# A change to a kernel

A Trainium2 kernel in Tile. Each change is traced through the code before it is run; then its result is given, and at the end why.

## The inputs

From the reference program:

~~~python
D_MODEL = 1024
BATCH = 1
SEQ = 256
DEPTH = 1
ATTN_HEADS = 16
HEAD_DIM = 64
ATTN_WIDTH = ATTN_HEADS * HEAD_DIM
DILATED_PATTERNS = ((128, 1), (512, 4), (2048, 16))
SSD_HEADS = 16
SSD_HEAD_DIM = 64
SSD_WIDTH = SSD_HEADS * SSD_HEAD_DIM
SSD_GROUPS = 2
SSD_HEADS_PER_GROUP = SSD_HEADS // SSD_GROUPS
SSD_STATE = 128
SSD_CHUNK = 128
CONV_WIDTH = 5
XBC_WIDTH = SSD_WIDTH + 2 * SSD_GROUPS * SSD_STATE
MIX_WIDTH = ATTN_WIDTH + SSD_WIDTH
IN_PROJ_WIDTH = 3 * ATTN_WIDTH + SSD_WIDTH + XBC_WIDTH + 2 * SSD_HEADS
N_EXPERTS = 32
TOP_K = 4
EXPERT_FF = 1024
SWIGLU_ALPHA = 1.702
SWIGLU_LIMIT = 7.0
RMS_EPS = 1e-6
N_MOD = 6
kernel_name = 'hybrid_dilated_attn_ssd_moe_block'
~~~

The reference program's inputs, by name, type and shape:

~~~text
x: float32 [1, 256, 1024]
c: float32 [1, 1024]
w_ada: float32 [1, 1024, 6144]
b_ada: float32 [1, 6144]
g_pre_mix: float32 [1, 1024]
g_post_mix: float32 [1, 1024]
w_in: float32 [1, 1024, 5664]
conv_w: float32 [1, 5, 1536]
conv_b: float32 [1, 1536]
dt_bias: float32 [1, 2, 16]
a_log: float32 [1, 2, 16]
d_skip: float32 [1, 16]
g_ssd_norm: float32 [1, 1024]
w_out: float32 [1, 2048, 1024]
g_pre_ffn: float32 [1, 1024]
g_post_ffn: float32 [1, 1024]
w_router: float32 [1, 1024, 32]
b_router: float32 [1, 32]
w_gate_up: float32 [1, 32, 1024, 2048]
b_gate_up: float32 [1, 32, 2048]
w_down: float32 [1, 32, 1024, 1024]
b_down: float32 [1, 32, 1024]
~~~

## The kernel

This version passes the check below. Parts that the changes do not touch are left out, as marked.

~~~python
from contextlib import ExitStack
import numpy as np
import concourse.bass as bass
import concourse.tile as tile
from concourse import mybir
from concourse._compat import with_exitstack
F32 = mybir.dt.float32
F32R = mybir.dt.float32r
BF16 = mybir.dt.bfloat16
I32 = mybir.dt.int32
AF = mybir.ActivationFunctionType
OP = mybir.AluOpType
ET = mybir.EngineType
PSUM = bass.MemoryType.PSUM
P = 128
S = 256
D = 1024
KD = D // P
NE = 32
FF = 1024
HEADS = 16
C = 64
NBLK = S // C
# ... lines 24 to 34 stand in the diff
    p = np.arange(P)
# ... lines 36 to 46 stand in the diff
        e3=(row % 32 == np.arange(NE)[None, :]) & (row < 96),
        blk=row // 32 == np.arange(4)[None, :],
        dist=dist, lnc=np.where(count > 0, np.log(np.maximum(count, 1)), NEG))
    def pack(names):
        return np.ascontiguousarray(np.concatenate([t[n] for n in names], axis=1).astype(np.float32))
    return pack(KEEP), pack(KEEPB), pack(MIXC)
def views(t, sizes):
    o, got = 0, {}
    for n, w in sizes.items():
        got[n] = t[:, o:o + w]
# ... lines 57 to 59 left out
def tile_hybrid_block(
    ctx: ExitStack,
    tc: tile.TileContext,
    x, c, w_ada, b_ada, g_pre_mix, g_post_mix, w_in, conv_w, conv_b, dt_bias, a_log,
    d_skip, g_ssd_norm, w_out, g_pre_ffn, g_post_ffn, w_router, b_router,
    w_gate_up, b_gate_up, w_down, b_down, keep, keepb, mixc, out,
    dbg=None,
):
    nc = tc.nc
    pe, act, dve, pool, sp = nc.tensor, nc.scalar, nc.vector, nc.gpsimd, nc.sync
    ctx.enter_context(tc.manual_schedule())
    out_rows = out[0]
    def tap(name, ap):
        if dbg is not None and name in dbg:
            act.dma_start(dbg[name], ap)
    loads = []
# ... lines 76 to 93 stand in the diff
    W_MOE = len(loads)
    for e in range(NE):
        for k in range(KD):
            add_k(w_gate_up[0, e], k, 1, 0, 2 * FF)
        for k in range(0, KD, 2):
            add_k(w_down[0, e], k, 2, 0, D)
    free, wt, wpool = [], {}, {}
    ring = {"next": 0, "done": 0}
    def consumed(n):
        while ring["done"] < n:
            free.append(wpool[ring["done"]])
            ring["done"] += 1
        while free and ring["next"] < len(loads):
            i, pl = ring["next"], free.pop(0)
            shape, src = loads[i]
            t = pl.tile([P, SLOT], F32, name=f"w{i}", tag="w")
            sp.dma_start(t.rearrange("p (k n) -> p k n", k=shape[1]), src.rearrange("(k p) n -> p k n", p=P))
            wt[i], wpool[i] = t, pl
            ring["next"] += 1
    wa = ctx.enter_context(tc.tile_pool(name="wa", bufs=RING_A, side="right"))
    pers = ctx.enter_context(tc.tile_pool(name="pers", bufs=1))
    free.extend([wa] * RING_A)
# ... lines 116 to 133 stand in the diff
    dve.memset(ones_b, 1.0)
    def rstd_of(dst, ssum):
        dve.tensor_scalar(dst, ssum, 1.0 / D, EPS, op0=OP.mult, op1=OP.add)
        pool.tensor_tensor(out=dst, in0=dst, in1=nhalf, op=OP.pow)
    lg = pers.tile([P, 2, NE], F32, name="lg")
    mask = pers.tile([P, 2, NE], F32, name="mask")
    mask_b = pers.tile([P, 2, NE], BF16, name="mask_b")
    top = pers.tile([P, 2, 8], F32, name="top")
    mix_pools = ExitStack()
    mx = mix_pools.enter_context(tc.tile_pool(name="mx", bufs=1))
    mp = mix_pools.enter_context(tc.tile_pool(name="mp", bufs=1, space=PSUM))
    def ps(tag, bufs):
        return mp.tile([P, 512], F32, name="ps_" + tag, tag=tag, bufs=bufs)
    def big(name):
        return mx.tile([P, 1040], F32, name=name, tag="big", bufs=5)
    def blk(tag):
        return mx.tile([P, S], F32, name="blk_" + tag, tag="blk_" + tag, bufs=KD)
    mcx = mx.tile([P, 768], F32, name="mcx")
    dist, lnc = mcx[:, 0:384], mcx[:, 384:768]
# ... lines 153 to 159 stand in the diff
    part_pools = ExitStack()
    wp = part_pools.enter_context(tc.tile_pool(name="wp", bufs=1))
    in_pools = ExitStack()
    mi = in_pools.enter_context(tc.tile_pool(name="mi", bufs=1))
    hh_ = mi.tile([P, KD, S], F32, name="hh")
    hl_ = mi.tile([P, KD, S], F32, name="hl")
    hh, hl = hh_.bitcast(F32R), hl_.bitcast(F32R)
    cvb = mi.tile([P, 4, S], F32, name="cvb")
    cbm = mi.tile([P, 2, 512], F32, name="cbm")
    mct = mi.tile([P, 384], F32, name="mct")
    le_ones, ones_ge, le_f, ge_f = mct[:, 0:256], mct[:, 128:384], mct[:, 0:128], mct[:, 256:384]
    vec = cvb[:, 0, :].rearrange("p (a n) -> p a n", a=2)
    dtc = mi.tile([P, 4], F32, name="dtc")
    dsk = mx.tile([P, 8], F32, name="dsk")
    wdt = cvb[:, 1, :].rearrange("p (k n) -> p k n", k=KD)
    act.dma_start(xt, x[0].rearrange("(t p) d -> p t d", p=P))
    vo = {}
# ... lines 177 to 209 stand in the diff
    for t in range(2):
        dve.tensor_scalar(xn[:, t, :], xt[:, t, :], tiny[:, 2 + t:3 + t], None, op0=OP.mult)
# ... lines 212 to 228 stand in the diff
            while bg_list:
                try:
                    next(bg_list[0])
                    break
                except StopIteration:
                    bg_list.pop(0)
            else:
# ... lines 236 to 262 stand in the diff
    dve.tensor_sub(wd[1].bitcast(F32R).rearrange("p (k r n) -> p k r n", k=KD, r=4), dt_b,
                   wd[0].rearrange("p (k r n) -> p k r n", k=KD, r=4))
    wdr = [w.bitcast(F32R).rearrange("p (k m) -> p k m", k=KD) for w in wd]
    ptx = [ps("bc", 2), ps("bc", 2), ps("pj", 3), ps("pj", 3)]
    for k in range(KD):
# ... lines 268 to 275 stand in the diff
        src = ptx[k // 2][:, (k % 2) * 256:(k % 2) * 256 + 256]
        full = big("hfull")[:, 0:S]
# ... lines 278 to 283 stand in the diff
        act.activation(hi.bitcast(F32R), src, AF.Copy)
        (dve, pool)[a].tensor_sub(lo.bitcast(F32R), src, hi)
        if a:
            consumed(i + 1)
        return hi.bitcast(F32R), lo.bitcast(F32R)
    def mm3(out_ap, a, b, first, last):
        (ah, al), (bh_, bl) = a, b
        for i, (u, v) in enumerate(((ah, bh_), (ah, bl), (al, bh_))):
            pe.matmul(out_ap, u, v, start=first and i == 0, stop=last and i == 2, skip_group_check=True)
    def unit(pj, h, hi, lo, tokens):
        hi3, lo3 = [w.rearrange("p (k n) -> p k n", k=4) for w in (hi, lo)]
        for kk in range(4):
            k = 4 * h + kk
            for i in range(2):
                cs = slice(128 * i, 128 * i + 128)
                a, b = (hi3[:, kk, cs], lo3[:, kk, cs]), (hh[:, k, :], hl[:, k, :])
                if tokens:
                    a, b = (hh[:, k, cs], hl[:, k, cs]), (hi3[:, kk, :], lo3[:, kk, :])
                mm3(pj[:, 256 * i:256 * i + 256], a, b, k == 0 and i == 0, k == KD - 1)
    halo = big("halo").rearrange("p (i n) -> p i n", i=4)
    pool.memset(halo[:, :, 0:2], 0.0)
    pool.memset(halo[:, :, S + 2:S + 4], 0.0)
    def conv_in(pj, n):
        xr = halo[:, 2 * (n % 2):2 * (n % 2) + 2, :]
        act.activation(xr[:, :, 2:S + 2], pj.rearrange("p (i s) -> p i s", i=2), AF.Copy)
        return xr
    def conv_taps(xr, chs):
# ... lines 311 to 317 stand in the diff
        for t in range(1, 5):
            for i in range(2):
# ... lines 320 to 326 stand in the diff
            parts[m] = split(W_IN[order[m // 2]], m % 2)
    ahead(0)
    pdt = ps("pj", 3)
    for k in range(KD):
        mm3(pdt[:, 0:S], (wdr[0][:, k], wdr[1][:, k]),
            (hh[:, k, :], hl[:, k, :]), k == 0, k == KD - 1)
    def softplus_dt():
        u, a_, s_, s2, pp, dd = [flat_v[0:64, S * i:S * i + S] for i in range(6)]
        dve.tensor_scalar(u, pdt[0:64, 0:S], dtc[0:64, 0:1], None, op0=OP.add)
        dve.scalar_tensor_tensor(a_, u, -1.0, u, op0=OP.mult, op1=OP.max)
        act.activation(dtc[32:64, 2:3], dtc[32:64, 1:2], AF.Exp)
        act.activation(a_, a_, AF.Exp, scale=-1.0)
        dve.tensor_scalar(dtc[32:64, 3:4], dtc[32:64, 2:3], -1.0, None, op0=OP.mult)
        dve.tensor_scalar(s2, a_, 2.0, None, op0=OP.add)
# ... lines 341 to 343 left out
        dve.tensor_scalar(pp, s2, 1.0 / 13, None, op0=OP.mult)
        for dgr in (11, 9, 7, 5, 3):
            dve.scalar_tensor_tensor(pp, pp, 1.0 / dgr, s2, op0=OP.add, op1=OP.mult)
        dve.scalar_tensor_tensor(pp, pp, 1.0, s_, op0=OP.add, op1=OP.mult)
        dve.tensor_scalar(u, u, 0.0, None, op0=OP.max)
        dve.scalar_tensor_tensor(pp, pp, 2.0, u, op0=OP.mult, op1=OP.add)
        dve.tensor_scalar(dd, pp, dtc[0:64, 3:4], None, op0=OP.mult)
        return dd
    ddt = mi.tile([P, 2, 96], F32, name="ddt")
    at3 = mi.tile([P, S], BF16, name="at3")
# ... lines 354 to 356 left out
    def cumulate(dd):
        pt = ps("t", 2)
# ... lines 359 to 367 left out
        for i, (t, o, tab, lo, hi) in enumerate(seq):
# ... lines 369 to 400 left out
    BLK = ((0, 256, 0, 0, 0), (256, 128, 1, 0, 128), (384, 128, 0, 1, 0), (512, 256, 1, 1, 0))
    mt = {}
    def ssd_decay(h):
        pb = [ps("bc", 2), ps("bc", 2)]
        for dr in range(2):
# ... lines 406 to 408 left out
            lo = 128 if dr == 0 else 0
            d0 = 0 if dr == 0 else 128
            pe.matmul(pb[dr][:, 0:256], sel_h, at3, start=True, stop=False, skip_group_check=True)
            pe.matmul(pb[dr][:, d0:d0 + 128], kbv["ident"], tab, start=False, stop=True, skip_group_check=True)
            pe.matmul(pb[dr][:, 256:384], sel_h, at3[:, lo:lo + 128], start=True, stop=False, skip_group_check=True)
            pe.matmul(pb[dr][:, 256:384], kbv["ident"], tab, start=False, stop=True, skip_group_check=True)
        ee = big("ee")
        for o, n, t, dr, lo in BLK:
            src = 0 if n == 256 else 256
            act.activation(ee[:, o:o + n], pb[dr][:, src:src + n], AF.Exp, bias=natok[:, t, h + 16 * dr:h + 16 * dr + 1])
        for o, n, t, dr, lo in BLK:
            dve.scalar_tensor_tensor(ee[:, o:o + n], ee[:, o:o + n], ddt[:, t, 16 * dr + h:16 * dr + h + 1],
                                     cbm[:, h // 8, 256 * t + lo:256 * t + lo + n], op0=OP.mult, op1=OP.mult)
        mt[h] = ee
    ysqs, zp, ap = {}, {}, {}
    def ssd_out(j):
        py = ps("t", 2)
        ms = [mt.pop(2 * j), mt.pop(2 * j + 1)]
        for i, b in enumerate((0, 3, 1, 2)):
            o, n, t, dr, lo = BLK[b]
            for q in range(2):
                hd = 2 * j + q
                pe.matmul(py[64 * q:64 * q + 64, lo:lo + n], xtk[:, t, 64 * hd:64 * hd + 64], ms[q][:, o:o + n],
                          start=(i == 0), stop=(i >= 2), tile_position=(0, 64 * q), skip_group_check=True)
        t1 = mx.tile([P, S], F32, name="yt", tag="yt", bufs=2)
        dve.scalar_tensor_tensor(t1, cvx[j], dsk[:, j:j + 1], py[:, 0:S], op0=OP.mult, op1=OP.add)
        dve.tensor_mul(t1, t1, zT[j])
        ysq = mx.tile([P, S], F32, name="ysq", tag="yt", bufs=2)
        act.activation(ysq, t1, AF.Square, scale=0.5)
        zh, zl = blk("z"), blk("c")
        act.activation(zh.bitcast(F32R), t1, AF.Copy, scale=ghalf[:, j:j + 1])
# ... lines 440 to 451 stand in the diff
                xs_tok(t, hf)
            yield
        for j in range(9):
            if j < 8:
                ssd_decay(2 * j)
                yield
                ssd_decay(2 * j + 1)
            if j > 0:
                ysqs[j - 1] = ssd_out(j - 1)
# ... lines 461 to 466 left out
    def att_scores(j):
        pair = [ps("bc", 2), ps("bc", 2)]
        for t in range(2):
            for q in range(2):
                lo = 64 * q
                pe.matmul(pair[q][:, 256 * t:256 * t + 256], qT[j][lo:lo + 64, 128 * t:128 * t + 128],
                          kT[j][lo:lo + 64, :], start=True, stop=True)
        pr = []
        scs = big("sc")
        for q in range(2):
            h = 2 * j + q
            tb = mx.tile([P, 384], F32, name="tb", tag="tb", bufs=2)
            dve.scalar_tensor_tensor(tb, dist, -slopes[h], lnc, op0=OP.mult, op1=OP.add)
            sc = scs[:, 512 * q:512 * q + 512].rearrange("p (t k) -> p t k", t=2)
            st = mx.tile([P, 8], F32, name="st", tag="st", bufs=4)
# ... lines 482 to 487 left out
            for t in range(2):
                act.activation(sc[:, t, :], sc[:, t, :], AF.Exp, bias=st[:, 2 + t:3 + t],
                               accum_out=st[:, 4 + t:5 + t])
# ... lines 491 to 537 left out
    def evac(n, pj):
        c0 = order[n]
        v3 = pj.rearrange("p (i s) -> p i s", i=2)
        if c0 >= 4096:
# ... lines 542 to 544 left out
            cc = conv_taps(xr, (ch, ch + 1))
# ... lines 546 to 569 left out
        else:
            j = c0 // 128
            for i in range(2):
                qT[j + i] = blk("q")
                dve.tensor_scalar(qT[j + i], v3[:, i], 0.125, None, op0=OP.mult)
            yield
    after = {}
# ... lines 577 to 580 left out
    for n, c0 in enumerate(order):
        if n == 2:
            bg_list.append(cumulate(dd))
# ... lines 584 to 586 left out
        if n == 7:
            bg_list.append(ssd_bg())
        if n == 14:
            bg_list.append(att_bg())
        pj = ps("pj", 3)
        for h in range(2):
            hi, lo = parts.pop(2 * n + h)
            follow(n - 2 if h else n - 1)
            ahead(2 * n + h + 2)
            if n == 0 and h == 0:
                dd = softplus_dt()
            unit(pj, h, hi, lo, 2048 <= c0 < 3072)
# ... lines 599 to 655 stand in the diff
    while bg_list:
# ... lines 657 to 671 stand in the diff
    def norm_of(o, t):
        dve.tensor_add(tiny[:, o + 4 + t:o + 5 + t], tiny[:, o + 2 * t:o + 1 + 2 * t], tiny[:, o + 1 + 2 * t:o + 2 + 2 * t])
        rstd_of(tiny[:, o + 4 + t:o + 5 + t], tiny[:, o + 4 + t:o + 5 + t])
        return tiny[:, o + 4 + t:o + 5 + t]
    junk = vt[:, 0, 0:512]
    rs2 = []
    def residual(t, acc):
# ... lines 679 to 707 stand in the diff
        dve.match_replace(out=mask[:, t, :], in_to_replace=top[:, t, :], in_values=lg[:, t, :], imm_value=-3.0e38)
        dve.tensor_tensor(mask[:, t, :], mask[:, t, :], lg[:, t, :], op=OP.not_equal)
        dve.tensor_copy(mask_b[:, t, :], mask[:, t, :])
# ... lines 711 to 721 stand in the diff
    mix_pools.close()
    wc = ctx.enter_context(tc.tile_pool(name="wc", bufs=RING_C, side="right"))
    free.extend([wc] * RING_C)
    consumed(0)
    mo = ctx.enter_context(tc.tile_pool(name="mo", bufs=1))
    mq = ctx.enter_context(tc.tile_pool(name="mq", bufs=1, space=PSUM))
    def pq(tag, bufs):
        return mq.tile([P, 512], F32, name="pq_" + tag, tag=tag, bufs=bufs)
    rank = mo.tile([P, 2, NE], F32, name="rank")
    cnt = mo.tile([1, NE], I32, name="cnt")
    prk = pq("m", 2).rearrange("p (a n) -> p a n", n=NE)
# ... lines 733 to 737 left out
    dve.scalar_tensor_tensor(rank, mask, -FAR, prk[:, 0:2, :], op0=OP.mult, op1=OP.add)
    def gather(e0, n, lo, cs, tag):
        sel = mo.tile([P, 2, n, cs], F32, name="sel", tag="sel", bufs=2)
        for i in range(n):
            for t in range(2):
                dve.tensor_scalar(sel[:, t, i, :], slots[:, lo:lo + cs], rank[:, t, e0 + i:e0 + i + 1], rs2[t],
                                  op0=OP.is_equal, op1=OP.mult)
        w = n * cs
        xg = mo.tile([P, KD, w], F32, name="xg", tag=tag, bufs=2 if tag == "xg" else 1)
        kn = min(KD, 512 // w)
        for q in range(KD // kn):
            p = pq("m", 2)
            for i in range(kn):
                k = q * kn + i
                for t in range(2):
                    pe.matmul(p[:, w * i:w * i + w], res[:, t, k * 128:(k + 1) * 128],
                              sel[:, t].rearrange("p n c -> p (n c)"), start=(t == 0), stop=(t == 1))
            for i in range(kn):
# ... lines 756 to 767 stand in the diff
    for t in range(2):
        dve.tensor_scalar(st2[:, t, 0:1], top[:, t, 0:1], -1.0, None, op0=OP.mult)
        act.activation(comb[:, t, :], lg[:, t, :], AF.Exp, bias=st2[:, t, 0:1])
        dve.scalar_tensor_tensor(comb[:, t, :], comb[:, t, :], 1.0, mask[:, t, :], op0=OP.mult, op1=OP.mult,
                                 accum_out=st2[:, t, 1:2])
    dve.reciprocal(st2[:, :, 2], st2[:, :, 1])
    for t in range(2):
        dve.tensor_scalar(comb[:, t, :], comb[:, t, :], st2[:, t, 2:3], None, op0=OP.mult)
    tap("comb", comb)
    bd = mo.tile([NE, D], F32, name="bd", tag="xg", bufs=2)
    act.dma_start(bd, b_down[0])
    oacc = [[mq.tile([P, 512], F32, name=f"o{t}{hf}", tag=f"o{2 * t + hf}") for hf in range(2)] for t in range(2)]
    def start_out():
        combT = mo.tile([NE, S], F32, name="combT", tag="sg")
        p = pq("m", 2)
        for t in range(2):
            pe.transpose(p[0:NE, 128 * t:128 * t + 128], comb[:, t, :], ident)
        act.activation(combT, p[0:NE, 0:S], AF.Copy)
        for t in range(2):
            for hf in range(2):
                pe.matmul(oacc[t][hf], combT[:, 128 * t:128 * t + 128], bd[:, 512 * hf:512 * hf + 512],
                          start=True, stop=False, skip_group_check=True)
    def gate_up(e, xg, c0, cs):
        pg, pu = pq("g", 1), pq("u", 1)
        nt, w = P // cs, FF // (P // cs)
        for k in range(KD):
            wk = wt[W_MOE + 12 * e + k]
            for dst, off in ((pg, 0), (pu, FF)):
                for q in range(nt):
                    o = off + w * q
                    pe.matmul(dst[cs * q:cs * q + cs, 0:w], xg[:, k, c0:c0 + cs], wk[:, o:o + w],
                              start=(k == 0), stop=False, tile_position=(0, cs * q), skip_group_check=True)
        for i in range(3):
            for dst, off in ((pg, 0), (pu, FF)):
                for q in range(nt):
                    b, o = divmod(off + w * q, 512)
                    pe.matmul(dst[cs * q:cs * q + cs, 0:w],
                              kbv["ident"][:, 32 * b + e:32 * b + e + 1].to_broadcast([P, cs]), bias3[:, i, o:o + w],
                              start=False, stop=(i == 2), tile_position=(0, cs * q), skip_group_check=True)
        return pg[:, 0:w], pu[:, 0:w]
    def glu(pg, pu, u, cs):
        w = FF // (P // cs)
        g = mo.tile([P, 512], F32, name="g", tag="g")[:, 0:w]
        s = mo.tile([P, 512], F32, name="sg", tag="sg")[:, 0:w]
        u = u[:, 0:w]
        dve.tensor_scalar(g, pg, 7.0, None, op0=OP.min)
        act.activation(s, g, AF.Sigmoid, scale=1.702)
        dve.tensor_scalar(u, pu, 7.0, -7.0, op0=OP.min, op1=OP.max)
        dve.scalar_tensor_tensor(u, u, 1.0, g, op0=OP.add, op1=OP.mult)
        dve.tensor_mul(u, u, s)
    def down_scatter(e, u, lo, cs):
# ... lines 819 to 836 left out
        else:
            for q in range(nt):
                if q % 2:
                    act.activation(sT[:, q], p[:, 0:S], AF.Copy, scale=kv["blk"][:, q:q + 1])
                else:
                    dve.tensor_scalar(sT[:, q], p[:, 0:S], kv["blk"][:, q:q + 1], None, op0=OP.mult)
        py = pq("g", 1)
        for k in range(KD):
            wk = wt[W_MOE + 12 * e + 8 + k // 2]
            for q in range(nt):
                o = 1024 * (k % 2) + w * q
                pe.matmul(py[cs * q:cs * q + cs, 0:w], a4[:, k % nj, k // nj, :], wk[:, o:o + w],
                          start=(k == 0), stop=(k == KD - 1), tile_position=(0, cs * q), skip_group_check=True)
        y = mo.tile([P, 512], F32, name="y", tag="y")
        dve.tensor_copy(y[:, 0:w], py[:, 0:w])
        for t in range(2):
            for q in range(nt):
                hf, o = divmod(w * q, 512)
                ts_ = slice(128 * t, 128 * t + 128)
                if nt == 2:
                    pe.matmul(oacc[t][hf], sT[64 * q:64 * q + 64, 0, ts_], y[64 * q:64 * q + 64, :],
                              start=False, stop=False, tile_position=(64 * q, 0), skip_group_check=True)
                else:
                    pe.matmul(oacc[t][hf][:, o:o + w], sT[:, q, ts_], y[:, 0:w], start=False, stop=False,
                              skip_group_check=True)
    engines = [ET.PE, ET.Activation, ET.DVE]
    def either(n, lim, f):
        with tc.If(n > lim) as big_one:
            f(64)
        with big_one.Else():
            f(32)
    MORE = ((64, 32), (96, 64), (160, 64), (224, 32))
    def more(n, f):
        with tc.If(n > C):
            for i, (lo, cs) in enumerate(MORE):
# ... lines 872 to 897 stand in the diff
            act.activation(jk, oacc[t][hf], AF.Square, accum_out=tiny[:, 4 + 2 * t + hf:5 + 2 * t + hf])
        rs = norm_of(4, t)
        for hf, sl in enumerate(halves):
            fo = mo.tile([P, 512], F32, name="fo", tag="gu"[hf])
            dve.scalar_tensor_tensor(fo, oacc[t][hf], rs, gbf[:, sl], op0=OP.mult, op1=OP.mult)
            dve.tensor_add(res[:, t, sl], fo, res[:, t, sl])
            sp.dma_start(out_rows[128 * t:128 * t + 128, sl], res[:, t, sl])
_INS = ['x', 'c', 'w_ada', 'b_ada', 'g_pre_mix', 'g_post_mix', 'w_in', 'conv_w', 'conv_b', 'dt_bias', 'a_log',
        'd_skip', 'g_ssd_norm', 'w_out', 'g_pre_ffn', 'g_post_ffn', 'w_router', 'b_router',
        'w_gate_up', 'b_gate_up', 'w_down', 'b_down']
_OUTS = [((1, 256, 1024), 'float32')]
def kernel(**inputs):
# ... lines 910 to 914 left out
    inputs = dict(inputs)
    inputs['keep'], inputs['keepb'], inputs['mixc'] = make_consts()
    nc = _bacc.Bacc("TRN2", target_bir_lowering=False, num_devices=1)
    arrays, args = {}, []
    for name in _INS + ['keep', 'keepb', 'mixc']:
        a = _np.ascontiguousarray(inputs[name])
        arrays[f"in_{name}_dram"] = a
        args.append(nc.dram_tensor(f"in_{name}_dram", a.shape, _mybir.dt.from_np(a.dtype), kind="ExternalInput").ap())
    for i, (shape, dtype) in enumerate(_OUTS):
        dt = _mybir.dt.from_np(_np.dtype(dtype))
        args.append(nc.dram_tensor(f"out_{i}_dram", shape, dt, kind="ExternalOutput").ap())
# ... lines 926 to 930 left out
~~~

## The check

Each version is built for the chip and then run in the instruction-level simulator with its race detector on. The run must end, and the outputs must be finite and agree with the reference within bounds. A version can fail by a data race, a semaphore race, a deadlock, NaN or inf, wrong values, a read of memory that it has not written, or a refusal by the build. The simulator fills memory that was never written with NaN and refuses most reads of bytes that still belong to an earlier tile. Tile gives a tile its slot at its first write; tiles of one tag take their slots in the order in which the code first writes them, while other ready work may be reordered; a deadlock over slots is found when the kernel is built. The race detector takes semaphore waits and drains, with what follows from them, as order. Queue order serves between TensorE's matmuls and transposes, except in the row-tile case below; on another engine it does not order a compute instruction's write after an earlier compute instruction's read, whatever the distance. It also counts as data races, when nothing orders them, two engines on one PSUM bank and 32-partition quadrant, reads included; two matmuls from different row tiles of one tiling mode into one bank and quadrant; and two Pool instructions in which different Q7 cores both read or both write the same 16 partitions, the cores being counted from each operand's start partition. A wait on an engine's compute instruction covers its earlier compute instructions. Most reads of SBUF or PSUM bytes last written under another tensor's name are refused, padding included.

## Change 1, to the kernel above

~~~diff
--- before.py
+++ after.py
@@ -24,11 +24,12 @@
 EPS = 1e-6
 SLOT = 2048
 RING_A = 7
-RING_B = 6
+RING_B = 3
 RING_C = 6
+ADA_AT = 6
 FAR = 4096.0
 NEG = -1e30
-KEEP = dict(ident=128, slots=S, ones=128, pick=128, blk=4)
+KEEP = dict(ident=128, slots=S, ones=128, blk=4)
 KEEPB = dict(lt=128, e3=NE, ident=128, up=128, low=128)
 MIXC = dict(le=128, ones=128, ge=128, dist=384, lnc=384)
 def make_consts():
@@ -36,11 +37,9 @@
     rel = np.arange(384)[None, :] - 128 - p[:, None]
     dist = np.abs(rel).astype(np.float64)
     count = (dist <= 64) * 1 + (rel % 4 == 0) * 1 + (rel % 16 == 0) * 1
-    pick = np.zeros((P, P))
-    pick[0::32] = 1.0
     row, colm = p[:, None], p[None, :]
     t = dict(
-        ident=np.eye(P), ones=np.ones((P, P)), pick=pick,
+        ident=np.eye(P), ones=np.ones((P, P)),
         slots=np.broadcast_to(np.arange(S)[None, :] - FAR, (P, S)),
         lt=row < colm, le=row <= colm, ge=row >= colm,
         up=np.where(row <= colm, 0.0, NEG), low=np.where(row >= colm, 0.0, NEG),
@@ -76,18 +75,17 @@
     def add_k(mat, k0, nk, c0, ncol):
         loads.append(([P, nk, ncol], mat[k0 * P:(k0 + nk) * P, c0:c0 + ncol]))
         return len(loads) - 1
-    W_ADA = [0] * 3
-    def add_ada(g):
-        W_ADA[g] = len(loads)
-        for k in range(KD):
-            add_k(w_ada[0], k, 1, g * 2048, 2048)
-    add_ada(0)
-    W_IN = {}
-    for c0 in (5120, 5376, 4096, 3072, 0, 1024, 2048):
-        for cc in ([c0] if c0 > 5000 else range(c0, c0 + 1024, 256)):
-            W_IN[cc] = add_k(w_in[0], 0, KD, cc, 256)
-    add_ada(1)
-    add_ada(2)
+    W_ADA = [add_k(w_ada[0], k, 1, 0, 2048) for k in range(KD)]
+    order = [5120, 5376] + [b + o for b in (4096, 3072, 0, 1024, 2048) for o in range(0, 1024, 256)]
+    W_IN, W_MOD = {}, []
+    def add_mod():
+        W_MOD.append(add_k(w_ada[0], 0, KD, 2048 + 256 * len(W_MOD), 256))
+    for n, c0 in enumerate(order):
+        W_IN[c0] = add_k(w_in[0], 0, KD, c0, 256)
+        if n > ADA_AT:
+            add_mod()
+    while len(W_MOD) < 16:
+        add_mod()
     W_OUT = {}
     for k in (8, 10, 12, 14, 0, 2, 4, 6):
         W_OUT[k] = add_k(w_out[0], k, 2, 0, D)
@@ -116,18 +114,18 @@
     consumed(0)
     kc = pers.tile([P, sum(KEEP.values())], F32, name="kc")
     kv = views(kc, KEEP)
-    ident, slots, pick = kv["ident"], kv["slots"], kv["pick"]
+    ident, slots = kv["ident"], kv["slots"]
     xt = pers.tile([P, 2, D], F32, name="xt")
-    colv = pers.tile([P, 160], F32, name="colv")
+    colv = pers.tile([P, 168], F32, name="colv")
     kb = pers.tile([P, sum(KEEPB.values())], BF16, name="kb")
     kbv = views(kb, KEEPB)
     ones_b = pers.tile([P, P], BF16, name="ones_b")
     bias3 = pers.tile([P, 3, 512], BF16, name="bias3")
     wr = pers.tile([P, KD, NE], F32, name="wr")
     clog = pers.tile([P, NE], F32, name="clog")
-    prow = pers.tile([P, 512], F32, name="prow")
     tiny = pers.tile([P, 24], F32, name="tiny")
-    modT = pers.tile([P, 32], F32, name="modT")
+    modT = pers.tile([P, 48], F32, name="modT")
+    gp = pers.tile([P, 16], F32, name="gp")
     g1 = pers.tile([P, 16], F32, name="g1")
     nhalf = tiny[:, 23:24]
     dve.memset(nhalf, -0.5)
@@ -153,7 +151,6 @@
     qT, kT, zT, cvx = {}, {}, {}, {}
     vt = mx.tile([P, 2, D], F32, name="vt")
     xtk = mx.tile([P, 2, D], F32, name="xtk")
-    gbm = mx.tile([P, D], F32, name="gbm")
     ssq = mx.tile([P, 2], F32, name="ssq")
     flat_v = vt.rearrange("p t d -> p (t d)")
     bgu = flat_v[:, 0:512]
@@ -177,33 +174,36 @@
     r = 0
     dve.memset(vec, 0.0)
     for nm, src, n in (("c", c[0], 8), ("gpm", g_pre_mix[0], 8), ("bada", b_ada[0], 48),
-                       ("gpf", g_pre_ffn[0], 8), ("cb", conv_b[0], 12), ("gsn", g_ssd_norm[0], 8)):
+                       ("gpf", g_pre_ffn[0], 8), ("cb", conv_b[0], 12), ("gsn", g_ssd_norm[0], 8),
+                       ("gqm", g_post_mix[0], 8), ("gqf", g_post_ffn[0], 8)):
         act.dma_start(vec[r:r + n, 0, :], src.rearrange("(n q) -> n q", q=128))
         vo[nm] = r
         r += n
     act.dma_start(ident, keep[:, 0:P])
     act.dma_start(vec[0:60, 1, :], conv_w[0].rearrange("t (n q) -> (t n) q", q=128))
     dve.memset(dtc, 1.0)
-    sp.dma_start(wdt, w_in[0, :, 5632:5664].rearrange("(k p) n -> p k n", p=P))
-    for half in range(2):
-        sp.dma_start(dtc[32 * half:32 * half + 32, 0:1], dt_bias[0].rearrange("d (h o) -> (d h) o", o=1))
-    sp.dma_start(dtc[32:64, 1:2], a_log[0].rearrange("d (h o) -> (d h) o", o=1))
-    sp.dma_start(kc[:, P:], keep[:, P:])
-    sp.dma_start(mct, mixc[:, 0:384])
     kb_f = flat_v[:, 512:512 + sum(KEEPB.values())]
-    sp.dma_start(kb_f, keepb)
-    sp.dma_start(mcx, mixc[:, 384:1152])
-    for half in range(2):
-        sp.dma_start(dsk[64 * half:64 * half + 64, :],
-                     bass.AP(tensor=d_skip.tensor, offset=d_skip.offset + half, ap=[[0, 64], [2, 8]]))
-    sp.dma_start(wr, w_router[0].rearrange("(k p) e -> p k e", p=P))
-    sp.dma_start(clog, bass.AP(tensor=b_router.tensor, offset=b_router.offset, ap=[[0, P], [1, NE]]))
-    for q in range(4):
-        sp.dma_start(bgu[32 * q:32 * q + 32, :], b_gate_up[0][:, 512 * q:512 * q + 512])
+    def loads_dt():
+        sp.dma_start(wdt, w_in[0, :, 5632:5664].rearrange("(k p) n -> p k n", p=P))
+        for half in range(2):
+            sp.dma_start(dtc[32 * half:32 * half + 32, 0:1], dt_bias[0].rearrange("d (h o) -> (d h) o", o=1))
+        sp.dma_start(dtc[32:64, 1:2], a_log[0].rearrange("d (h o) -> (d h) o", o=1))
+    def loads_late():
+        sp.dma_start(kc[:, P:], keep[:, P:])
+        sp.dma_start(mct, mixc[:, 0:384])
+        sp.dma_start(kb_f, keepb)
+        sp.dma_start(mcx, mixc[:, 384:1152])
+        for half in range(2):
+            sp.dma_start(dsk[64 * half:64 * half + 64, :],
+                         bass.AP(tensor=d_skip.tensor, offset=d_skip.offset + half, ap=[[0, 64], [2, 8]]))
+        sp.dma_start(wr, w_router[0].rearrange("(k p) e -> p k e", p=P))
+        sp.dma_start(clog, bass.AP(tensor=b_router.tensor, offset=b_router.offset, ap=[[0, P], [1, NE]]))
+        for q in range(4):
+            sp.dma_start(bgu[32 * q:32 * q + 32, :], b_gate_up[0][:, 512 * q:512 * q + 512])
     def col(nm, j):
         return colv[:, vo[nm] + j:vo[nm] + j + 1]
     for t in range(2):
-        act.activation(gbm, xt[:, t, :], AF.Square, accum_out=tiny[:, t:t + 1])
+        act.activation(vt[:, t, :], xt[:, t, :], AF.Square, accum_out=tiny[:, t:t + 1])
     for t in range(2):
         rstd_of(tiny[:, 2 + t:3 + t], tiny[:, t:t + 1])
     xn = xtk
@@ -212,17 +212,19 @@
     pv = ps("t", 2)
     pe.transpose(pv[:, 0:128], vec[:, 0, :], ident)
     pe.transpose(pv[:, 128:188], vec[0:60, 1, :], ident[0:60, 0:60])
-    dve.tensor_copy(colv[:, 0:92], pv[:, 0:92])
-    dve.tensor_copy(colv[:, 92:152], pv[:, 128:188])
+    dve.tensor_copy(colv[:, 0:108], pv[:, 0:108])
+    dve.tensor_copy(colv[:, 108:168], pv[:, 128:188])
     ghalf = mx.tile([P, KD], F32, name="ghalf")
     dve.tensor_scalar(ghalf, colv[:, vo["gsn"]:vo["gsn"] + 8], 0.5, None, op0=OP.mult)
     csT = mx.tile([P, KD], F32, name="csT")
     act.activation(csT, colv[:, 0:8], AF.Silu)
-    dve.tensor_copy(kb, kb_f)
-    for i in range(3):
-        pool.tensor_copy(bias3[:, i, :], bgu)
-        if i < 2:
-            pool.tensor_sub(bgu, bgu, bias3[:, i, :])
+    def bias_parts():
+        dve.tensor_copy(kb, kb_f)
+        for i in range(3):
+            pool.tensor_copy(bias3[:, i, :], bgu)
+            if i < 2:
+                pool.tensor_sub(bgu, bgu, bias3[:, i, :])
+    pssq = mp.tile([P, 512], F32, name="pssq", tag="ssq", bufs=1)
     bg_list = []
     def bg(n=1):
         for _ in range(n):
@@ -236,27 +238,38 @@
                 return
     def part(pl=None, bufs=3):
         return [(pl or wp).tile([P, 1024], F32, name="w" + n, tag="w" + n, bufs=bufs) for n in "hl"]
-    def ada(g):
+    def ada():
         pa = ps("pj", 3)
         for k in range(KD):
-            w = wt[W_ADA[g] + k]
+            w = wt[W_ADA[k]]
             for q in range(4):
                 pe.matmul(pa[32 * q:32 * q + 32, :], csT[:, k:k + 1].to_broadcast([P, 32]), w[:, 512 * q:512 * q + 512],
                           start=(k == 0), stop=(k == KD - 1), tile_position=(0, 32 * q))
-            consumed(W_ADA[g] + k + 1)
-            if k % 3 == 2:
-                bg()
+            consumed(W_ADA[k] + 1)
+            if k == 1:
+                loads_dt()
+        loads_late()
         ar = big("ar")[:, 0:512]
         act.activation(ar, pa, AF.Copy)
-        return ar
-    def ada_cols(ar, lo, hi, dst, boff):
         pt = ps("t", 2)
         for j in range(4):
             pe.transpose(pt[:, 128 * j:128 * j + 128], ar[:, 128 * j:128 * j + 128], ident)
-        n = hi - lo
-        src = pt.rearrange("p (j q r) -> p q j r", j=4, q=4)[:, lo:hi, :, 0]
-        b = colv[:, vo["bada"] + boff:vo["bada"] + boff + 4 * n].rearrange("p (q j) -> p q j", q=n)
-        dve.tensor_add(dst.rearrange("p (q j) -> p q j", q=n), src, b)
+        dve.tensor_add(modT[:, 0:16].rearrange("p (q j) -> p q j", q=4),
+                       pt.rearrange("p (j q r) -> p q j r", j=4, q=4)[:, :, :, 0],
+                       colv[:, vo["bada"]:vo["bada"] + 16].rearrange("p (q j) -> p q j", q=4))
+    def mod_tile(i):
+        w = wt[W_MOD[i]].rearrange("p (k n) -> p k n", k=KD)
+        acc = mx.tile([P, S], F32, name="macc", tag="macc", bufs=2)
+        eng = dve
+        eng.tensor_scalar(acc, w[:, 0, :], csT[:, 0:1], None, op0=OP.mult)
+        for k in range(1, KD):
+            eng.scalar_tensor_tensor(acc, w[:, k, :], csT[:, k:k + 1], acc, op0=OP.mult, op1=OP.add)
+        consumed(W_MOD[i] + 1)
+        return acc
+    def mod_sum(i, acc):
+        for b in range(2):
+            pe.matmul(pssq[:, 8 + 2 * i + b:9 + 2 * i + b], acc[:, 128 * b:128 * b + 128], kv["ones"][:, 0:1],
+                      start=(i == 0 and b == 0), stop=True, skip_group_check=True)
     wd = part()
     dt_b = wdt[:, :, None, :].to_broadcast([P, KD, 4, 32])
     act.activation(wd[0].bitcast(F32R).rearrange("p (k r n) -> p k r n", k=KD, r=4), dt_b, AF.Copy)
@@ -268,8 +281,7 @@
         for t in range(2):
             o = (k % 2) * 256 + t * 128
             pe.transpose(ptx[k // 2][:, o:o + 128], xn[:, t, k * 128:(k + 1) * 128], ident)
-    ar0 = ada(0)
-    ada_cols(ar0, 0, 4, modT[:, 0:16], 0)
+    ada()
     dve.scalar_tensor_tensor(g1[:, 0:8], modT[:, 8:16], 1.0, colv[:, vo["gpm"]:vo["gpm"] + 8],
                              op0=OP.add, op1=OP.mult)
     for k in range(KD):
@@ -278,6 +290,7 @@
         act.activation(full, src, AF.Identity, bias=modT[:, k:k + 1], scale=g1[:, k:k + 1])
         dve.tensor_copy(hh[:, k, :], full)
         dve.tensor_sub(hl[:, k, :], full, hh_[:, k, :])
+    bias_parts()
     def split(i, a, pl=None, bufs=3):
         src = wt[i][:, 1024 * a:1024 * a + 1024]
         hi, lo = part(pl, bufs)
@@ -311,7 +324,7 @@
         ctmp = big("ctmp")
         cc = [[ctmp[:, 512 * i + 256 * a:512 * i + 256 * a + 256] for a in range(2)] for i in range(2)]
         def wcol(t, i):
-            o = 92 + t * 12 + chs[i]
+            o = 108 + t * 12 + chs[i]
             return colv[:, o:o + 1]
         for i in range(2):
             act.activation(cc[i][0], xr[:, i, 0:S], AF.Identity, bias=col("cb", chs[i]), scale=wcol(0, i))
@@ -320,7 +333,6 @@
                 dve.scalar_tensor_tensor(cc[i][t % 2], xr[:, i, t:t + S], wcol(t, i), cc[i][1 - t % 2],
                                          op0=OP.mult, op1=OP.add)
         return [c[0] for c in cc]
-    order = [5120, 5376] + [b + o for b in (4096, 3072, 0, 1024, 2048) for o in range(0, 1024, 256)]
     parts = {}
     def ahead(m):
         if m < 2 * len(order):
@@ -440,12 +452,11 @@
         dve.scalar_tensor_tensor(zl.bitcast(F32R), t1, ghalf[:, j:j + 1], zh, op0=OP.mult, op1=OP.subtract)
         zp[j] = zh.bitcast(F32R), zl.bitcast(F32R)
         return ysq
-    pssq = mp.tile([P, 512], F32, name="pssq", tag="ssq", bufs=1)
     def ssd_sum(j):
         y = ysqs.pop(j)
         for t in range(2):
             pe.matmul(pssq[:, t:t + 1], y[:, 128 * t:128 * t + 128], kv["ones"][:, 0:1],
-                      start=(j == 0 and t == 0), stop=(j == 7), skip_group_check=True)
+                      start=False, stop=(j == 7), skip_group_check=True)
     def ssd_bg():
         for hf in range(2):
             for t in range(2):
@@ -599,57 +610,60 @@
             if h:
                 follow(n - 1)
             bg()
+        if n >= ADA_AT:
+            if n > ADA_AT:
+                mod_sum(n - ADA_AT - 1, macc)
+            macc = mod_tile(n - ADA_AT)
         after[n] = evac(n, pj)
     follow(n)
     in_pools.close()
-    ws = part_pools.enter_context(tc.tile_pool(name="ws", bufs=1))
-    brow, grow = xtk[:, 0, 0:512], xtk[:, 0, 512:1024]
-    pool.memset(xtk[:, 0, :], 0.0)
-    for i in range(2):
-        act.dma_start(grow[32 * i:32 * i + 1, :], g_post_mix[0:1, 512 * i:512 * i + 512])
-        act.dma_start(grow[64 + 32 * i:64 + 32 * i + 1, :], g_post_ffn[0:1, 512 * i:512 * i + 512])
-        act.dma_start(brow[32 * i:32 * i + 1, :], b_ada[0:1, 2048 + 512 * i:2048 + 512 * i + 512])
-        act.dma_start(brow[64 + 32 * i:64 + 32 * i + 1, :], b_ada[0:1, 5120 + 512 * i:5120 + 512 * i + 512])
-    ar1 = ada(1)
-    ada_cols(ar1, 2, 4, modT[:, 16:24], 24)
-    bg()
-    dve.tensor_add(prow[0:64, :], ar1[0:64, :], brow[0:64, :])
-    dve.tensor_mul(prow[0:64, :], prow[0:64, :], grow[0:64, :])
-    ar2 = ada(2)
-    ada_cols(ar2, 0, 2, modT[:, 24:32], 32)
-    bg()
-    dve.tensor_add(prow[64:128, :], ar2[64:128, :], brow[64:128, :])
-    dve.tensor_mul(prow[64:128, :], prow[64:128, :], grow[64:128, :])
-    dve.scalar_tensor_tensor(g1[:, 8:16], modT[:, 24:32], 1.0, colv[:, vo["gpf"]:vo["gpf"] + 8],
-                             op0=OP.add, op1=OP.mult)
-    for i in range(2):
-        pb = ps("pj", 3)
-        pe.matmul(pb, pick[32 * i:32 * i + 32, :], prow[32 * i:32 * i + 32, :], start=True, stop=True)
-        act.activation(gbm[:, 512 * i:512 * i + 512], pb, AF.Copy)
-    pcl = ps("pj", 3)
-    for k in range(KD):
-        pe.matmul(pcl[:, 0:NE], modT[:, 16 + k:17 + k].to_broadcast([P, P]), wr[:, k, :],
-                  start=(k == 0), stop=(k == KD - 1))
-    dve.tensor_add(clog, clog, pcl[:, 0:NE])
+    wb = ctx.enter_context(tc.tile_pool(name="wb", bufs=RING_B, side="right"))
+    free.extend([wb] * RING_B)
+    consumed(0)
+    mod_sum(15, macc)
+    m_gate, m_shift, m_scale, m_gf = [modT[:, 16 + 8 * i:24 + 8 * i] for i in range(4)]
+    dve.tensor_add(modT[:, 16:48], pssq[:, 8:40], colv[:, vo["bada"] + 16:vo["bada"] + 48])
+    dve.tensor_copy(ssq, pssq[:, 0:2])
+    dve.tensor_mul(gp[:, 0:8], m_gate, colv[:, vo["gqm"]:vo["gqm"] + 8])
+    dve.tensor_mul(gp[:, 8:16], m_gf, colv[:, vo["gqf"]:vo["gqf"] + 8])
+    dve.scalar_tensor_tensor(g1[:, 8:16], m_scale, 1.0, colv[:, vo["gpf"]:vo["gpf"] + 8], op0=OP.add, op1=OP.mult)
+    def to_rows(gcol, diag, dst, bank):
+        d3 = diag.rearrange("p (k n) -> p k n", k=KD)
+        pool.tensor_tensor(out=d3, in0=ident[:, None, :].to_broadcast([P, KD, P]),
+                           in1=gcol[:, :, None].to_broadcast([P, KD, P]), op=OP.mult)
+        for hf in range(2):
+            pb = bank()
+            pe.matmul(pb, kv["ones"], diag[:, 512 * hf:512 * hf + 512], start=True, stop=True)
+            act.activation(dst[:, 512 * hf:512 * hf + 512], pb, AF.Copy)
+    def rest_of_mod():
+        pcl = ps("t", 2)
+        for k in range(KD):
+            pe.matmul(pcl[:, 0:NE], m_shift[:, k:k + 1].to_broadcast([P, P]), wr[:, k, :],
+                      start=(k == 0), stop=(k == KD - 1))
+        dve.tensor_add(clog, clog, pcl[:, 0:NE])
+        pool.tensor_tensor(out=wr, in0=wr, in1=g1[:, 8:16][:, :, None].to_broadcast([P, KD, NE]), op=OP.mult)
+        gbm = big("gbm")[:, 0:D]
+        to_rows(gp[:, 0:8], big("diag")[:, 0:D], gbm, lambda: ps("t", 2))
+        return gbm
     mixs = xtk
-    dve.tensor_copy(ssq, pssq[:, 0:2])
     for t in range(2):
         rstd_of(ssq[:, t:t + 1], ssq[:, t:t + 1])
     res = xt
     def out_half(acc, k, t, ab, w):
         for hf, to in enumerate(acc):
             mm3(to, [v[:, 128 * t:128 * t + 128] for v in ab], [v[:, 512 * hf:512 * hf + 512] for v in w], k == 0, k == 7)
-    def out_parts(k, *where):
-        return split(W_OUT[k - k % 2], k % 2, *where)
+    def out_parts(k):
+        return split(W_OUT[k - k % 2], k % 2)
     half_a = [[ps("pj", 3), ps("pj", 3)], [ps("pj", 3), ps("ssq", 1)]]
     zw = {k: out_parts(8 + k) for k in range(2)}
-    aw = {}
     for k in range(KD):
         for t in range(2):
             out_half(half_a[t], k, t, zp[k], zw[k])
+            bg()
         if k + 2 < KD:
             zw[k + 2] = out_parts(10 + k)
-        bg()
+        if k == 1:
+            gbm = rest_of_mod()
     for t in range(2):
         for hf in range(2):
             dve.tensor_scalar(mixs[:, t, 512 * hf:512 * hf + 512], half_a[t][hf], ssq[:, t:t + 1], None, op0=OP.mult)
@@ -657,15 +671,15 @@
         bg()
     acc = [[ps("pj", 3), ps("pj", 3)], [ps("pj", 3), ps("ssq", 1)]]
     aw = {k: out_parts(k) for k in range(2)}
-    for k in range(2, 5):
-        aw[k] = out_parts(k, ws)
-    for k in range(2):
+    for k in range(5):
         for t in range(2):
             out_half(acc[t], k, t, ap[k], aw[k])
+        aw[k + 2] = out_parts(k + 2)
     for k in range(5, KD):
-        aw[k] = out_parts(k)
+        if k not in aw:
+            aw[k] = out_parts(k)
     def mix_tile(t):
-        for k in range(2, KD):
+        for k in range(5, KD):
             out_half(acc[t], k, t, ap[k], aw[k])
         return acc[t]
     halves = [slice(0, 512), slice(512, 1024)]
@@ -679,29 +693,30 @@
         for hf, sl in enumerate(halves):
             dve.tensor_add(mixs[:, t, sl], acc[hf], mixs[:, t, sl])
             act.activation(junk, mixs[:, t, sl], AF.Square, accum_out=tiny[:, 4 + 2 * t + hf:5 + 2 * t + hf])
-        rs = norm_of(4, t)
+        dve.tensor_add(tiny[:, 8 + t:9 + t], tiny[:, 4 + 2 * t:5 + 2 * t], tiny[:, 5 + 2 * t:6 + 2 * t])
+        rs = tiny[:, 8 + t:9 + t]
+        rstd_of(rs, rs)
+        for sl in halves:
+            dve.tensor_mul(mixs[:, t, sl], mixs[:, t, sl], gbm[:, sl])
         for hf, sl in enumerate(halves):
-            dve.scalar_tensor_tensor(mixs[:, t, sl], mixs[:, t, sl], rs, gbm[:, sl], op0=OP.mult, op1=OP.mult)
-            dve.tensor_add(res[:, t, sl], res[:, t, sl], mixs[:, t, sl])
+            dve.scalar_tensor_tensor(res[:, t, sl], mixs[:, t, sl], rs, res[:, t, sl], op0=OP.mult, op1=OP.add)
             act.activation(junk, res[:, t, sl], AF.Square, accum_out=tiny[:, 10 + 2 * t + hf:11 + 2 * t + hf])
-        rs2.append(norm_of(10, t))
     def route(t):
-        h2 = []
+        pl = ps("t", 2)
         for b in range(2):
             p = ps("bc", 2)
             for i in range(4):
                 k = 4 * b + i
                 pe.transpose(p[:, 128 * i:128 * i + 128], res[:, t, 128 * k:128 * k + 128], ident)
-            s = big("h2")[:, 0:512].rearrange("p (k n) -> p k n", k=4)
+            s = big("h2")[:, 0:512]
             if b == 0:
-                dve.tensor_mul(s, p.rearrange("p (k n) -> p k n", k=4), g1[:, 8:12][:, :, None].to_broadcast([P, 4, 128]))
+                dve.tensor_copy(s, p)
             else:
-                for i in range(4):
-                    act.activation(s[:, i, :], p[:, 128 * i:128 * i + 128], AF.Copy, scale=g1[:, 12 + i:13 + i])
-            h2.append(s)
-        pl = ps("t", 2)
-        for k in range(KD):
-            pe.matmul(pl[:, 0:NE], h2[k // 4][:, k % 4, :], wr[:, k, :], start=(k == 0), stop=(k == KD - 1))
+                act.activation(s, p, AF.Copy)
+            for i in range(4):
+                k = 4 * b + i
+                pe.matmul(pl[:, 0:NE], s[:, 128 * i:128 * i + 128], wr[:, k, :], start=(k == 0), stop=(k == KD - 1))
+        rs2.append(norm_of(10, t))
         dve.scalar_tensor_tensor(lg[:, t, :], pl[:, 0:NE], rs2[t], clog, op0=OP.mult, op1=OP.add)
         dve.max(out=top[:, t, :], in_=lg[:, t, :])
         dve.memset(top[:, t, 4:8], 3.0e38)
@@ -711,11 +726,11 @@
     residual(0, mix_tile(0))
     acc1 = mix_tile(1)
     part_pools.close()
-    wb = ctx.enter_context(tc.tile_pool(name="wb", bufs=RING_B, side="right"))
-    free.extend([wb] * RING_B)
+    wb2 = ctx.enter_context(tc.tile_pool(name="wb2", bufs=3, side="right"))
+    free.extend([wb2] * 3)
     consumed(W_MOE)
+    residual(1, acc1)
     route(0)
-    residual(1, acc1)
     route(1)
     tap("res1", res)
     tap("lg", lg)
@@ -756,12 +771,12 @@
                 k = q * kn + i
                 if i % 2:
                     act.activation(xg[:, k, :], p[:, w * i:w * i + w], AF.Identity,
-                                   bias=modT[:, 16 + k:17 + k], scale=g1[:, 8 + k:9 + k])
+                                   bias=m_shift[:, k:k + 1], scale=g1[:, 8 + k:9 + k])
                 else:
                     dve.tensor_scalar(xg[:, k, :], p[:, w * i:w * i + w], g1[:, 8 + k:9 + k],
-                                      modT[:, 16 + k:17 + k], op0=OP.mult, op1=OP.add)
+                                      m_shift[:, k:k + 1], op0=OP.mult, op1=OP.add)
         return xg
-    nxt = gather(0, 2, 0, C, "xg")
+    nxt = gather(0, 1, 0, C, "xg")
     dve.tensor_copy(cnt, prk[0:1, 2, :])
     comb = mo.tile([P, 2, NE], F32, name="comb")
     st2 = mo.tile([P, 2, 4], F32, name="st2")
@@ -872,26 +887,23 @@
                 with tc.If(n > lo):
                     f(i, lo, cs)
     for e in range(NE):
-        if e % 2 == 0:
+        if e == 0 or e % 2:
             xg = nxt
         n = nc.values_load(cnt[0:1, e:e + 1], engines=engines, min_val=0, max_val=S)
         u = mo.tile([P, 512], F32, name="u", tag="u")
         ux = [mo.tile([P, FF * cs // P], F32, name=f"ux{i}", tag=f"ux{i}") for i, (lo, cs) in enumerate(MORE)]
-        either(n, 32, lambda cs: glu(*gate_up(e, xg, C * (e % 2), cs), u, cs))
+        either(n, 32, lambda cs: glu(*gate_up(e, xg, C * (e > 0 and e % 2 == 0), cs), u, cs))
         more(n, lambda i, lo, cs: glu(*gate_up(e, gather(e, 1, lo, cs, "xgx"), 0, cs), ux[i], cs))
         consumed(W_MOE + 12 * e + 8)
         if e == 0:
             start_out()
-        if e % 2 == 0 and e + 2 < NE:
-            nxt = gather(e + 2, 2, 0, C, "xg")
+        if e % 2 == 0 and e + 1 < NE:
+            nxt = gather(e + 1, min(2, NE - 1 - e), 0, C, "xg")
         either(n, 32, lambda cs: down_scatter(e, u, 0, cs))
         more(n, lambda i, lo, cs: down_scatter(e, ux[i], lo, cs))
         consumed(W_MOE + 12 * e + 12)
     gbf = mo.tile([P, D], F32, name="gbf", tag="xg", bufs=2)
-    for i in range(2):
-        p = pq("m", 2)
-        pe.matmul(p, pick[64 + 32 * i:96 + 32 * i, :], prow[64 + 32 * i:96 + 32 * i, :], start=True, stop=True)
-        act.activation(gbf[:, 512 * i:512 * i + 512], p, AF.Copy)
+    to_rows(gp[:, 8:16], mo.tile([P, D], F32, name="diag", tag="xg", bufs=2), gbf, lambda: pq("m", 2))
     for t in range(2):
         for hf in range(2):
             jk = mo.tile([P, 512], F32, name="jk", tag="sg")
~~~

### Trace

1. The diff, in order.
   - Constants: RING_B 6→3, ADA_AT=6 added, `pick` leaves KEEP and make_consts.
   - Loads: ada group 0 stays as 8 tiles. The rest of w_ada becomes 16 W_MOD tiles of 256 columns, interleaved with W_IN after n=6.
   - pers: prow goes, colv grows to 168, modT to 48, gp[16] is new. mx: gbm goes.
   - vec gains gqm and gqf rows.
   - The sync-queue loads move into `loads_dt()` and `loads_late()`. The Square scratch moves from gbm to vt.
   - colv copies become 0:108 and 108:168, with the conv column base at 108. kb and bias3 work moves into `bias_parts()`.
   - pssq is allocated earlier. `ada()` handles one group and calls the deferred loads. mod_tile (tag macc, bufs 2) and mod_sum (pssq columns 8..39) are new.
   - `ada()` replaces ada(0), and ssd_sum now uses start=False.
   - After the input loop: ws goes, wb (3) opens earlier, to_rows and rest_of_mod are new, the out-projection split order changes.
   - residual, route, wb2, gather pairing and gbf change.

2. Load ring. Indices: ada 0..7, W_IN for n=0..7 at 8..15, W_MOD[0]=16, W_IN for n=8 at 17, W_MOD[1]=18. Could mod_tile free a slot before an earlier tile is used? At n=6, h=1, `ahead(2 * n + h + 2)` is ahead(15), which splits the second half of the n=7 tile (15) and calls consumed(16). mod_tile(0) then calls consumed(17). At n=7 ahead(17) finishes index 17, then mod_tile(1) takes 18. At n=20 ahead(43) ends the last W_IN tile before mod_tile(14), and n=21 takes mod_tile(15). The order is monotone, so this closes.

3. Columns and flags of pssq. Tile i, half b goes to column 8+2i+b: i=0 gives 8 and 9, i=7 gives 22 and 23, i=15 gives 38 and 39. `modT[:, 16:48]` reads 8:40 and adds bada 16..47, so the counts match. Gate, shift, scale, gate sit at 16, 24, 32, 40, the order the old boff 24 and 32 imply. Does the one start=True wipe ssd_sum's partial sums? The Trainium skill's PSUM page states that a first_mm matmul clears the written bits of the whole 2 KiB bank on the quadrants it writes, and that later matmuls overwrite where a bit is clear. mod_sum(0) is issued at the end of n=7. ssd_bg joins at the start of n=7 and must pass xs_tok and two ssd_decay calls before any ssd_out, so ssd_sum(0) comes later. Its first write finds clear bits and overwrites. This closes.

4. vec rows: 8+8+48+8+12+8+8+8=108. The transpose yields 108 columns, and conv_w's 60 land at 108..167. `o = 108 + t * 12 + chs[i]` peaks at 108+48+11=167, inside 168. This closes.

5. Deferred loads: for each buffer, is every reader after its new writer?
   - `loads_late()` runs in ada after its k loop. kc[:, P:] (ones, slots, blk) is first read by mod_sum and later code; mct, mcx, dsk, wr and clog are read later too. kb_f and bgu lie in vt, which the Square scratch writes earlier, and `bias_parts()` follows `ada()`. All close.
   - `loads_dt()` is called only by `if k == 1: loads_dt()` inside `ada()`. It writes wdt, dtc[...,0:1] and dtc[32:64,1:2]. dtc is read in softplus_dt, after ada, so that part closes. wdt needs its own step.

6. Who reads wdt? `dt_b = wdt[:, :, None, :].to_broadcast([P, KD, 4, 32])`, then `act.activation(wd[0]..., dt_b, AF.Copy)` and `dve.tensor_sub(wd[1]..., dt_b, wd[0]...)`. These three lines are unchanged top-level code just after `wd = part()`. The later order is: wdr, ptx, the transposes of xn, then `ada()`, and only in its second trip (k=1) `loads_dt()`. So the ScalarE copy and the VectorE subtract are traced before the only DMA into wdt.
   Does anything else write those bytes first? wdt is `cvb[:, 1, :]`, bytes 1024..2047 of cvb in each partition. The earlier writes to cvb go through `vec`, which is `cvb[:, 0, :]`: `dve.memset(vec, 0.0)`, the row loads and the conv_w load into `vec[0:60, 1, :]`, all within bytes 0..1023. conv evacuation comes later. Before the change `sp.dma_start(wdt, ...)` stood ahead of the copy in program order; now it is behind.
   Could scheduling put the DMA first? Dependencies come from the traced order: a read followed by a write of the same bytes makes the DMA wait for the readers. So the copy takes all 8·32 columns of never-written SBUF. This holds on every schedule.

7. Remaining places, briefly.
   - Space: wb's 3 slots of 8 KiB replace ws's 24 KiB, and wb2's 3 take wp's place, so the later total stays 6 slots. mx loses 4 KiB (gbm) and gains 2 KiB (macc); pers loses prow. No growth.
   - Split tiles: at k, aw[k+1] and aw[k+2] live, at most three pairs, matching bufs=3.
   - gbm holds one of five "big" slots until residual(1). halo already holds one through the conv tiles of the input loop while others turn over, so a long-lived one is likely no cycle.
   - PSUM: bc 2, pj 3, t 2, ssq 1 is 8 banks.
   - `to_rows` on Pool reads only SBUF (ident, gp), so the rule that GpSimd cannot reach PSUM is kept.
   - gather pairs: nxt for e=0 is one expert, then (1,2), (3,4), ..., (31). Offset `C * (e > 0 and e % 2 == 0)` picks the second half for even e. It closes.
   - The earlier copy of pssq[:, 0:2] rests on ssd_bg having run out by n=21. The last lines of `ssd_bg` are left out, so that is not settled here, and it would come far later in the run.

8. Weighing. The load ring, pssq bits, columns, space and pairing close. The wdt read stands ahead of its only writer, independent of timing, near the start of the kernel. The forecast is a refusal at the ScalarE copy into wd[0], as a read of memory never written, met before any NaN could travel to dt or the output.

Verdict before the run: it reads memory that it has not written, or goes out of bounds (chance of passing: 3 in 100).

### Result

The version read memory that it had not written, or went out of bounds.

~~~text
RuntimeError: Attempt to read data for sbuf tensor cvb_113 (id: 35) accessed memory that's uninitialized
~~~

## Trying a fix

Step 6 found it: `cvb_113` is the `cvb` tile whose row 1 is `wdt`; 113 and 35 are only labels. The repair moves the split of `wdt` behind `ada()`, which keeps the deferred load; `wd` is first needed by `pdt`.

~~~diff
--- before.py
+++ after.py
@@ -271,10 +271,4 @@
             pe.matmul(pssq[:, 8 + 2 * i + b:9 + 2 * i + b], acc[:, 128 * b:128 * b + 128], kv["ones"][:, 0:1],
                       start=(i == 0 and b == 0), stop=True, skip_group_check=True)
-    wd = part()
-    dt_b = wdt[:, :, None, :].to_broadcast([P, KD, 4, 32])
-    act.activation(wd[0].bitcast(F32R).rearrange("p (k r n) -> p k r n", k=KD, r=4), dt_b, AF.Copy)
-    dve.tensor_sub(wd[1].bitcast(F32R).rearrange("p (k r n) -> p k r n", k=KD, r=4), dt_b,
-                   wd[0].rearrange("p (k r n) -> p k r n", k=KD, r=4))
-    wdr = [w.bitcast(F32R).rearrange("p (k m) -> p k m", k=KD) for w in wd]
     ptx = [ps("bc", 2), ps("bc", 2), ps("pj", 3), ps("pj", 3)]
     for k in range(KD):
@@ -291,4 +285,10 @@
         dve.tensor_copy(hh[:, k, :], full)
         dve.tensor_sub(hl[:, k, :], full, hh_[:, k, :])
+    wd = part()
+    dt_b = wdt[:, :, None, :].to_broadcast([P, KD, 4, 32])
+    act.activation(wd[0].bitcast(F32R).rearrange("p (k r n) -> p k r n", k=KD, r=4), dt_b, AF.Copy)
+    dve.tensor_sub(wd[1].bitcast(F32R).rearrange("p (k r n) -> p k r n", k=KD, r=4), dt_b,
+                   wd[0].rearrange("p (k r n) -> p k r n", k=KD, r=4))
+    wdr = [w.bitcast(F32R).rearrange("p (k m) -> p k m", k=KD) for w in wd]
     bias_parts()
     def split(i, a, pl=None, bufs=3):
~~~

The DMA into `wdt` now precedes both readers in program order, so each waits for it. `wd` still takes the first `wh` and `wl` slots, ahead of `ahead(0)`, so slot order and space stay the same. The main risk is a second fault, since the run stopped early: the sums in `pssq` and the use of `gbm` have not run yet. Both trace clean in the printed lines, so a pass is likely. Chance of passing: 77 in 100.

The patched version passed the check.

The pass bears out the order of the DMA into `wdt` and its two readers, in the simulator; the patched version was not run on a chip. This is a cure, with the deferred loads kept. It gives up running the `wdt` split ahead of `ada()`. The forecast's "Both trace clean in the printed lines" is too strong: that the `pssq` sums are complete before `dve.tensor_copy(ssq, pssq[:, 0:2])` rests on left-out lines.

## Why change 1 failed

The rule that decides the case comes from the check's text: a version can fail by a read of memory that it has not written. In the earlier kernel `sp.dma_start(wdt, ...)` stood ahead of the two reading lines in program order, so they waited for it.

A chip would be harmed too (not run): by the code, leftover SBUF bytes would be split into `wdr` and multiplied into `pdt`.

The trace in hindsight. Step 6 decided it, and it holds. Step 3 miscounts: the printed `ssd_bg` loop makes four `ssd_decay` calls before `ssd_out(0)`, not two, which only puts `ssd_sum(0)` later. Step 4 says that the transpose yields 108 columns; it writes `pv[:, 0:128]`, and the copy takes 108 of those, so its conclusion stands. Step 8's choice of the ScalarE copy stays likely, since the message prints only the tensor. Step 3 (`ssd_sum(0)` after `mod_sum(0)`) and step 7 (the copy of `pssq[:, 0:2]`, and `ssd_bg` having run out by n=21) rest partly on left-out lines. The patched version keeps both places unchanged and passed, which settles them for the simulator only. The runs showed no second fault.

To carry over. When a load is moved into a function that is called later, find every reader of its destination that stayed in place, and check that the new call comes before each in program order.
